# A change to a kernel

A Trainium2 kernel in Tile for eight cores. Each change is traced through the code before it is run; then its result is given, and at the end why.

## The inputs

From the reference program:

~~~python
D_MODEL = 1024
BATCH = 1
SEQ = 256
DEPTH = 2
N_Q_HEADS = 8
N_KV_HEADS = 2
HEAD_DIM = 128
Q_GROUP = N_Q_HEADS // N_KV_HEADS
ATTN_WIDTH = N_Q_HEADS * HEAD_DIM
KV_WIDTH = N_KV_HEADS * HEAD_DIM
ROPE_AXIS_DIM = HEAD_DIM // 2
ROPE_THETA = 10000.0
GRID_W = 64
Q_BLOCK = 128
LRU_WIDTH = D_MODEL
LRU_BLOCKS = 8
LRU_BLOCK_W = LRU_WIDTH // LRU_BLOCKS
CONV_WIDTH = 4
CONV_PAD_LEFT = 2
CONV_PAD_RIGHT = 1
LRU_C = 8.0
N_BRANCHES = 2
IN_WIDTH = ATTN_WIDTH + 2 * KV_WIDTH + 2 * LRU_WIDTH + N_BRANCHES * D_MODEL
D_FF = 2816
N_EXPERTS = 8
TOP_K = 2
EXPERT_FF = 3584
N_DENSE = (DEPTH + 1) // 2
N_MOE = DEPTH // 2
N_MOD = 6
NORM_EPS = 1e-6
kernel_name = "hybrid_rglru_gqa_axialrope_moe_encoder"
~~~

The reference program's inputs, by name, type and shape, before any split over the cores:

~~~text
x: bfloat16 [1, 256, 1024]
c: bfloat16 [1, 1024]
w_mod: bfloat16 [2, 1024, 6144]
b_mod: bfloat16 [2, 6144]
w_in: bfloat16 [2, 1024, 5632]
q_norm_gain: bfloat16 [2, 128]
k_norm_gain: bfloat16 [2, 128]
conv_w: bfloat16 [2, 4, 1024]
conv_b: bfloat16 [2, 1024]
lru_w_a: bfloat16 [2, 2, 8, 128, 128]
lru_b_a: bfloat16 [2, 2, 1024]
lru_w_x: bfloat16 [2, 2, 8, 128, 128]
lru_b_x: bfloat16 [2, 2, 1024]
lru_lambda: bfloat16 [2, 2, 1024]
w_o_attn: bfloat16 [2, 1024, 1024]
w_o_lru: bfloat16 [2, 1024, 1024]
w_out: bfloat16 [2, 1024, 1024]
ffn_w_gate: bfloat16 [1, 1024, 2816]
ffn_w_up: bfloat16 [1, 1024, 2816]
ffn_w_down: bfloat16 [1, 2816, 1024]
router_w: bfloat16 [1, 1024, 8]
router_b: bfloat16 [1, 8]
moe_w_gate: bfloat16 [1, 8, 1024, 3584]
moe_w_up: bfloat16 [1, 8, 1024, 3584]
moe_w_down: bfloat16 [1, 8, 3584, 1024]
final_gain: bfloat16 [1024]
~~~

## The kernel

This version passes the check below. Parts that the changes do not touch are left out, as marked.

~~~python
import math
from contextlib import ExitStack, contextmanager, nullcontext
import numpy as np
import ml_dtypes
import concourse.tile as tile
import concourse.bass as bass
from concourse import mybir
ALL = ("core_a", "core_b", "hbm")
BF = mybir.dt.bfloat16
F32 = mybir.dt.float32
ACT = mybir.ActivationFunctionType
OP = mybir.AluOpType
GROUPS = [list(range(8))]
EPS = 1e-6
P = 128
S = 256
def input_shard_spec():
    return {
        "w_mod": (None, None, ALL),
        "conv_w": (None, None, ALL),
        "conv_b": (None, ALL),
        "lru_w_a": (None, None, ALL, None, None),
        "lru_w_x": (None, None, ALL, None, None),
        "lru_b_a": (None, None, ALL),
        "lru_b_x": (None, None, ALL),
        "lru_lambda": (None, None, ALL),
        "w_o_attn": (None, None, ALL),
        "w_o_lru": (None, None, ALL),
        "w_out": (None, None, ALL),
        "ffn_w_gate": (None, None, ALL),
        "ffn_w_up": (None, None, ALL),
        "ffn_w_down": (None, ALL, None),
        "moe_w_gate": (None, ("core_a",), None, ("core_b", "hbm")),
        "moe_w_up": (None, ("core_a",), None, ("core_b", "hbm")),
        "moe_w_down": (None, ("core_a",), ("core_b", "hbm"), None),
    }
def _consts():
    f = np.arange(32)
    inv = np.exp(-math.log(10000.0) * (2.0 * f / 64)).astype(np.float32)
    t = np.arange(256)
    ang = np.stack([(t // 64)[:, None] * inv, (t % 64)[:, None] * inv], axis=1)
    cos = np.stack([np.cos(ang)] * 2, axis=2).reshape(256, 128)
    sin = np.stack([-np.sin(ang), np.sin(ang)], axis=2).reshape(256, 128)
    cos = cos.reshape(2, 128, 128).transpose(1, 0, 2).reshape(128, 256)
    sin = sin.reshape(2, 128, 128).transpose(1, 0, 2).reshape(128, 256)
    ident = np.eye(128)
    ones = np.ones((128, 128))
    sel = np.zeros((128, 2, 32))
    for p in range(128):
        for tt in range(2):
            sel[p, tt, (p % 16) * 2 + tt] = 1.0
    before = np.triu(np.ones((128, 128)), 1)
    rowc = np.arange(256) + 1
    cb = np.concatenate([ident, ones, sel.reshape(128, 64), before, np.tile(rowc, (128, 1))], axis=1).astype(ml_dtypes.bfloat16)
    iota8 = np.arange(8)
    one4, pw2, e4 = np.ones(4), 2.0 ** np.arange(4), np.arange(4)
    pick_t = np.concatenate([one4 * v for v in (64, 64, 64, 64, 128, 192, 128, 64)])
    pick_w = np.concatenate([pw2, 0 * one4, one4, 0 * one4, one4, 8 * one4, (16 + e4) / 4, -pw2 / 4])
    blk = (np.arange(128)[:, None] % 32 == np.arange(128)[None] % 32) * 1.0
    cf = np.concatenate([ident, np.tile(iota8, (128, 1)), np.full((128, 2), -0.5), blk,
                         np.tile(pick_t, (128, 1)), np.tile(pick_w, (128, 1))], axis=1).astype(np.float32)
    cs = np.concatenate([cos, sin], axis=1).astype(np.float32)
    return cb, cf, cs
def kernel(tc, ins, outs):
    nc = tc.nc
    out = outs[0]
    V, A, G, T, SY = nc.vector, nc.scalar, nc.gpsimd, nc.tensor, nc.sync
    cb_np, cf_np, cs_np = _consts()
    cbd = nc.inline_tensor(cb_np, name="cb_const")
    cfd = nc.inline_tensor(cf_np, name="cf_const")
    csd = nc.inline_tensor(cs_np, name="cs_const")
    pid = nc.partition_id()
    with ExitStack() as es:
        es.enter_context(nc.allow_low_precision("bf16 operands"))
        pa = es.enter_context(tc.sbuf_pool(name="pa", bufs=1, side="left"))
        pp_cm = tc.psum_pool(name="pp", bufs=7)
        ppool = [pp_cm.__enter__()]
        turn = [0, False]
        def ps(shape, dt=F32):
            tag = "ps"
            if turn[1]:
                turn[0] += 1
                tag = ("ps", "psb")[turn[0] % 2]
            return ppool[0].tile(shape, dt, name="ps", tag=tag)
        def warm(a, n):
            jp = ppool[0].tile([P, 256], F32, name="warm", tag="warm", bufs=1)
            for _ in range(n):
                T.matmul(jp[:], ident, a, start=True, stop=True)
        bulk = []
        LAG = 4
        def load(o, i, paced=True, after=None):
            d = SY.dma_start(out=o, in_=i)
            if after is not None:
                tc.add_manual_dep(d.ins, after.ins.name,
                                  mybir.DependencyInfo(mybir.DependencyClass.Sync, mybir.DependencyReason.DATA), reason="pace")
            if paced and len(bulk) >= LAG:
                tc.add_manual_dep(d.ins, bulk[-LAG].ins.name,
                                  mybir.DependencyInfo(mybir.DependencyClass.Sync, mybir.DependencyReason.DATA), reason="pace")
            bulk.append(d)
        pend = []
        def later(o, i):
            pend.append((o, i))
        def feed(n, after):
            for j in range(min(n, len(pend))):
                load(*pend.pop(0), after=after if j == 0 else None)
        open_ = []
        @contextmanager
        def exchange(outs):
            with tc.collective(replica_groups=GROUPS, shared_outs=outs, sems=len(outs)) as cc:
                open_.append((cc, iter(cc.sems)))
                yield
                open_.pop()
        def send(dst, src, **pattern):
            cc, it = open_[-1]
            sem = next(it)
            inc = cc.remote_dma_broadcast_einops(dst, src, remote_sem=sem, **pattern)
            cc.wait_inc(sem, inc, acquire=[dst])
        def all_gather(dst, src):
            send(dst, src, repeat="R p f -> S p R f")
        cb = pa.tile([P, 704], BF, name="cb")
        cf = pa.tile([P, 330], F32, name="cf")
        ident, ones = cb[:, 0:128], cb[:, 128:256]
        sel = cb[:, 256:320].rearrange("p (t m) -> p t m", t=2)
        before, iotaS = cb[:, 320:448], cb[:, 448:704]
        identf, iota8, blk = cf[:, 0:128], cf[:, 128:136], cf[:, 138:266]
        mh_t = pa.tile([P, 2], F32, name="mhalf")
        G.memset(mh_t[:], -0.5)
        mhalf = mh_t[:]
        onesf = pa.tile([P, P], F32, name="onesf")
        G.memset(onesf[:], 1.0)
        modT = [None, pa.tile([P, 8, 6], F32, name="modT1")]
        x3k = pa.tile([P, 8, S], BF, name="x3k")
        rwhl = pa.tile([P, 2, 8, 8], BF, name="rwhl")
        lcst = pa.tile([P, 8], F32, name="lcst")
        sc2p = pa.tile([P, 8], F32, name="sc2p")
        giota = pa.tile([P, 4], F32, name="giota")
        Wg, Wu, Wd = {}, {}, {}
        def moe_tile(pool, e, w):
            d, n = ((Wg, "Wg"), (Wu, "Wu"), (Wd, "Wd"))[w]
            d[e] = pool.tile([P, 7, 1024] if w == 2 else [P, 8, 896], BF, name=f"{n}{e}")
        def moe_load(e, w):
            t = (Wg, Wu, Wd)[w][e]
            src = ins[("moe_w_gate", "moe_w_up", "moe_w_down")[w]][0, e]
            for a in range(0, 8 if w < 2 else 7):
                later(t[:, a], src[a * 128:(a + 1) * 128])
        for e, w in ((0, 0), (0, 1), (0, 2), (1, 0)):
            moe_tile(pa, e, w)
        pw_cm = tc.sbuf_pool(name="pw", bufs=1, side="right")
        pw = pw_cm.__enter__()
        pl_cm = tc.sbuf_pool(name="pl0", bufs=1, side="left")
        pl0 = pl_cm.__enter__()
        pm_cm = tc.sbuf_pool(name="pmod", bufs=1, side="right")
        pmod = pm_cm.__enter__()
        share = {"h0": "T0", "h1": "T1"}
        def tmp(shape, dt, name, bufs=1):
            name = share.get(name, name)
            return pw.tile(shape, dt, name=name, tag=name, bufs=bufs)
        modT[0] = pw.tile([P, 8, 6], F32, name="modT0")
        rb = {0: pw.tile([8, P], BF, name="rowc"), 8: pw.tile([96, P], BF, name="rowb")}
        rows2 = pw.tile([P, P], BF, name="rows2")
        xtok = pw.tile([P, 2, 1024], BF, name="sq", tag="sq")
        wmod = [pmod.tile([P, 8, 768], BF, name=f"wmod{l}") for l in range(2)]
        SY.dma_start(out=rb[0][:], in_=ins["c"].rearrange("o (k p) -> (o k) p", p=P))
        A.dma_start(out=cb[:], in_=cbd[:, :])
        SY.dma_start(out=xtok[:], in_=ins["x"][0].rearrange("(t p) f -> p t f", p=P))
        A.dma_start(out=rb[8][:], in_=ins["b_mod"].rearrange("l (k p) -> (l k) p", p=P))
        for a in range(0, 8, 4):
            load(wmod[0][:, a:a + 4, :], ins["w_mod"][0, a * 128:(a + 4) * 128].rearrange("(k p) f -> p k f", p=P), False)
        for o_, i_ in ((rows2[0:8, :], ins["conv_w"].rearrange("l j f -> (l j) f")),
                       (rows2[8:10, :], ins["conv_b"][:, :]),
                       (rows2[10:14, :], ins["lru_b_a"].rearrange("l d f -> (l d) f")),
                       (rows2[14:18, :], ins["lru_b_x"].rearrange("l d f -> (l d) f")),
                       (rows2[18:22, :], ins["lru_lambda"].rearrange("l d f -> (l d) f"))):
            A.dma_start(out=o_, in_=i_)
        kv = pid // 4
        offs = [pid * 128 + 1536, pid * 128, kv * 128 + 1024, kv * 128 + 1280, pid * 128 + 2560, pid * 128 + 3584, pid * 128 + 4608]
        def load_win(l, w, js):
            for j in js:
                for a in (0, 4):
                    (load if l == 0 else later)(w[:, a:a + 4, j, :], ins["w_in"][l, a * 128:(a + 4) * 128, bass.ds(offs[j], 128)].rearrange("(k p) f -> p k f", p=P))
        def load_wo(l, w):
            for i, n in enumerate(["w_o_attn", "w_o_lru", "w_out"]):
                for a in (0, 4):
                    (load if l == 0 else later)(w[:, i, a:a + 4], ins[n][l, a * 128:(a + 4) * 128].rearrange("(k p) f -> p k f", p=P))
        lruw = []
        def load_lru(l):
            w = pw.tile([P, 4, 128], BF, name=f"lruw{l}")
            (load if l == 0 else later)(w[:, 0:2, :], ins["lru_w_a"][l, :, 0].rearrange("d i j -> i d j"))
            (load if l == 0 else later)(w[:, 2:4, :], ins["lru_w_x"][l, :, 0].rearrange("d i j -> i d j"))
            lruw.append(w)
        win0 = pl0.tile([P, 8, 7, 128], BF, name="win0")
        wo0 = pl0.tile([P, 3, 8, 128], BF, name="wo0")
        wfg = pl0.tile([P, 8, 352], BF, name="wfg")
        wfu = pl0.tile([P, 8, 352], BF, name="wfu")
        wfd = pl0.tile([P, 3, 1024], BF, name="wfd")
        cs = pw.tile([P, 512], F32, name="thr", tag="thr")
        cosR, sinR = cs[:, 0:256], cs[:, 256:512]
        grow = pw.tile([P, 2, 2, 128], BF, name="grow")
        rwt = pw.tile([P, 8, 8], BF, name="rwt")
        rbt = pw.tile([P, 8], BF, name="rbt")
        load_win(0, win0, (0, 1, 2, 3))
        for o_, i_ in ((cs[:], csd[:, :]),
                       (grow[:, 0], ins["q_norm_gain"].rearrange("(o l) d -> o l d", o=1).broadcast_to([P, 2, 128])),
                       (grow[:, 1], ins["k_norm_gain"].rearrange("(o l) d -> o l d", o=1).broadcast_to([P, 2, 128]))):
            SY.dma_start(out=o_, in_=i_)
        SY.dma_start(out=cf[:], in_=cfd[:, :])
        load_lru(0)
        load_win(0, win0, (4, 5, 6))
        load_wo(0, wo0)
        for a in range(0, 8, 2):
            load(wmod[1][:, a:a + 2, :], ins["w_mod"][1, a * 128:(a + 2) * 128].rearrange("(k p) f -> p k f", p=P))
        SY.dma_start(out=rwt[:], in_=ins["router_w"][0].rearrange("(k p) e -> p k e", p=P))
        SY.dma_start(out=rbt[:], in_=ins["router_b"].broadcast_to([P, 8]))
        for a in range(0, 8, 2):
            load(wfg[:, a:a + 2], ins["ffn_w_gate"][0, a * 128:(a + 2) * 128].rearrange("(k p) f -> p k f", p=P))
            load(wfu[:, a:a + 2], ins["ffn_w_up"][0, a * 128:(a + 2) * 128].rearrange("(k p) f -> p k f", p=P))
        load(wfd[:, 0, :], ins["ffn_w_down"][0, 0:128])
        load(wfd[:, 1, :], ins["ffn_w_down"][0, 128:256])
        load(wfd[0:96, 2, :], ins["ffn_w_down"][0, 256:352])
        load_lru(1)
        moe_load(0, 0)
        vecs = pw.tile([P, 104], F32, name="vecs")
        def vec_rows(a, b):
            pr = ps([P, 104], BF)
            T.transpose(pr[:, 0:b - a], rb[a][:], ident[0:b - a, 0:b - a])
            return V.tensor_copy(out=vecs[:, a:b], in_=pr[:, 0:b - a])
        vec_rows(0, 8)
        cth = pw.tile([P, 8], F32, name="cth")
        A.activation(out=cth[:], in_=vecs[:, 0:8], func=ACT.Tanh, scale=0.5)
        cact2 = pw.tile([P, 8], F32, name="cact2")
        V.scalar_tensor_tensor(out=cact2[:], in0=cth[:], scalar=1.0, in1=vecs[:, 0:8], op0=OP.add, op1=OP.mult)
        cact = pw.tile([P, 8, 2], BF, name="cact")
        V.tensor_scalar(out=cact[:, :, 0], in0=cact2[:], scalar1=0.5, scalar2=None, op0=OP.mult)
        cact_last = V.scalar_tensor_tensor(out=cact[:, :, 1], in0=cact2[:], scalar=0.5, in1=cact[:, :, 0], op0=OP.mult, op1=OP.subtract)
        xts = []
        for kk in range(4):
            pt = ps([P, 2, S], BF)
            for i in range(2):
                for t in range(2):
                    k = 2 * kk + i
                    T.transpose(pt[:, i, t * 128:(t + 1) * 128], xtok[:, t, k * 128:(k + 1) * 128], ident)
            xts.append(pt)
        ss0 = pw.tile([P, 2], F32, name="ss0")
        jnk = pw.tile([P, 2, 1024], BF, name="hT", tag="hT")
        A.activation(out=jnk[:, 0], in_=xtok[:, 0], func=ACT.Square, accum_out=ss0[:, 0:1])
        with tc.issue_after(cact_last.ins):
            x_sq = V.scalar_tensor_tensor(out=jnk[:, 1], in0=xtok[:, 1], scalar=1.0, in1=xtok[:, 1], op0=OP.mult, op1=OP.mult, accum_out=ss0[:, 1:2])
        V.tensor_scalar(out=ss0[:], in0=ss0[:], scalar1=1.0 / 1024, scalar2=EPS, op0=OP.mult, op1=OP.add)
        rs0 = pw.tile([P, 2], F32, name="rs0")
        G.tensor_tensor(out=rs0[:], in0=ss0[:], in1=mhalf, op=OP.pow)
        pr2 = ps([P, 22], BF)
        T.transpose(pr2[:], rows2[0:22, :], ident[0:22, 0:22])
        vec2 = pw.tile([P, 22], F32, name="vec2")
        with tc.issue_after(x_sq.ins):
            V.tensor_copy(out=vec2[:], in_=pr2[:])
        lam = vec2[:, 18:22]
        sp_a = pw.tile([P, 4], F32, name="sp_a")
        V.scalar_tensor_tensor(out=sp_a[:], in0=lam, scalar=-1.0, in1=lam, op0=OP.mult, op1=OP.min)
        sp_e = pw.tile([P, 4], F32, name="sp_e")
        A.activation(out=sp_e[:], in_=sp_a[:], func=ACT.Exp)
        sp_l = pw.tile([P, 4], F32, name="sp_l")
        A.activation(out=sp_l[:], in_=sp_e[:], func=ACT.Ln, bias=1.0)
        sp_m = pw.tile([P, 4], F32, name="sp_m")
        V.tensor_scalar(out=sp_m[:], in0=lam, scalar1=-1.0, scalar2=0.0, op0=OP.mult, op1=OP.max)
        hb = pw.tile([P, 8], F32, name="hb")
        V.tensor_scalar(out=hb[:], in0=vec2[:, 10:18], scalar1=0.5, scalar2=None, op0=OP.mult)
        dg0 = pw.tile([P, 2, 128], F32, name="nm_d", tag="nm_d")
# ... lines 268 to 271 left out
        rsb0 = pw.tile([P, S], F32, name="nm_rsb", tag="nm_rsb")
# ... lines 273 to 276 left out
        def do_mod(l):
            mine = pw.tile([P, 6], F32, name=f"modmine{l}")
            half = pw.tile([P, 6], F32, name=f"modhalf{l}")
# ... lines 280 to 291 left out
            s_ = pw.tile([P, 2, 8], F32, name=f"sc_{l}")
# ... lines 293 to 295 left out
            b_ = pw.tile([P, 2, 8], BF, name=f"shb_{l}")
# ... lines 297 to 299 left out
            go = pw.tile([P, 6], F32, name=f"gown{l}")
            V.tensor_copy(out=go[:], in_=mf.rearrange("p (t k) -> p t k", k=8)[:, :, bass.ds(pid, 1)].rearrange("p t o -> p (t o)"))
            gh = pw.tile([P, 2], F32, name=f"gh{l}")
# ... lines 303 to 305 left out
        raws = [pw.tile([P, 8, 6], F32, name=f"modraw{l}") for l in range(2)]
# ... lines 307 to 309 left out
        xnT = pw.tile([P, 8, S], F32, name="agol", tag="agol")
        h0 = pw.tile([P, 8, S], BF, name="hT", tag="hT")
# ... lines 312 to 318 left out
        xown = [pw.tile([P, S], F32, name=f"xown{i}") for i in range(2)]
        diag = pw.tile([P, 2, 4, 128], BF, name="diag")
        gcos = pw.tile([P, 2, 2, 2, 128], F32, name="gcos")
        gsin = pw.tile([P, 2, 2, 2, 128], F32, name="gsin")
        def diags(l):
            for j in range(4):
                (V, G)[l].tensor_scalar(out=diag[:, l, j], in0=ident, scalar1=vec2[:, 4 * l + j:4 * l + j + 1], scalar2=None, op0=OP.mult)
        def tables(l):
            for t in range(2):
                for i in range(2):
                    gr = grow[:, i, l, :]
                    (V, G)[l].tensor_tensor(out=gcos[:, l, t, i], in0=cosR[:, t * 128:(t + 1) * 128], in1=gr, op=OP.mult)
                    (V, G)[l].tensor_tensor(out=gsin[:, l, t, i].rearrange("p (a h f) -> p a h f", a=2, h=2),
                                    in0=sinR[:, t * 128:(t + 1) * 128].rearrange("p (a h f) -> p a h f", a=2, h=2),
                                    in1=gr.rearrange("p (a h f) -> p a h f", a=2, h=2)[:, :, ::-1, :], op=OP.mult)
        cur = [0]
        class Fold:
            def __init__(f, x, l, which):
                f.x, f.sc = x, lambda k: sc[l][:, which, k:k + 1]
                f.h = pw.tile([P, 8, S], BF, name="hT", tag="hT")
                f.sq = pw.tile([P, 8, S], BF, name="sq", tag="sq")
                for kk in range(3):
                    A.activation(out=f.sq[:, 2 * kk:2 * kk + 2], in_=x[:, 2 * kk:2 * kk + 2, :], func=ACT.Square)
                for k in range(8):
                    V.tensor_scalar(out=f.h[:, k], in0=x[:, k, :], scalar1=f.sc(k), scalar2=None, op0=OP.mult)
                    if k == 3:
                        V.tensor_tensor(out=f.sq[:, 6:8], in0=x[:, 6:8, :], in1=x[:, 6:8, :], op=OP.mult)
            def low(f):
                f.lo = pw.tile([P, 8, S], BF, name="hlo", tag="hlo")
                for k in range(8):
                    V.scalar_tensor_tensor(out=f.lo[:, k], in0=f.x[:, k, :], scalar=f.sc(k), in1=f.h[:, k], op0=OP.mult, op1=OP.subtract)
# ... lines 350 to 365 left out
            def rows(f):
                prow = ps([P, S])
                T.matmul(prow[:], onesf[:], f.dg[:].rearrange("p t f -> p (t f)"), start=True, stop=True)
                f.rsb = tmp([P, S], F32, "nm_rsb")
                A.activation(out=f.rsb[:], in_=prow[:], func=ACT.Copy)
                pin = ps([1, S])
                for t in range(2):
                    T.matmul(pin[:, t * 128:(t + 1) * 128], f.inv[:, t:t + 1], identf, start=True, stop=True)
                f.irow = tmp([1, S], BF, "nm_ir")
                A.activation(out=f.irow[:], in_=pin[:], func=ACT.Copy)
        def bias_row(l, which, w, n, name):
            r = pw.tile([1, n], BF, name=name)
            for a in range(0, n, 448):
                b = min(n, a + 448)
                p_ = ps([1, 448])
                for k in range(8):
                    T.matmul(p_[:, 0:b - a], shbf[l][:, which, k:k + 1], w(k)[:, a:b], start=(k == 0), stop=(k == 7))
                V.tensor_copy(out=r[:, a:b], in_=p_[:, 0:b - a])
            return r
        up = [None]
        def update(psum, g, nx):
            src, dst = xown[cur[0]], xown[1 - cur[0]]
            xb = tmp([P, S], BF, "xb")
            up[0] = V.scalar_tensor_tensor(out=xb[:], in0=psum[:], scalar=g, in1=src[:], op0=OP.mult, op1=OP.add)
            V.scalar_tensor_tensor(out=dst[:], in0=psum[:], scalar=g, in1=src[:], op0=OP.mult, op1=OP.add)
            cur[0] = 1 - cur[0]
            all_gather(nx[:], xb[:])
            if nx is x3k:
                gate_row()
            else:
                warm(xb[:], 14)
            return nx
        def gate_row():
            dgg = pw.tile([P, 8, 128], F32, name="hlo", tag="hlo")
            for k in range(8):
                G.tensor_scalar(out=dgg[:, k], in0=identf, scalar1=m1f[:, 40 + k:41 + k], scalar2=None, op0=OP.mult)
            for i in range(2):
                pgr = ps([P, 512])
                T.matmul(pgr[:], onesf[:], dgg[:, 4 * i:4 * i + 4].rearrange("p k f -> p (k f)"), start=True, stop=True)
                A.activation(out=g2row[:, i * 512:(i + 1) * 512], in_=pgr[:], func=ACT.Copy)
        def mixer(l, f, h, hlo, win, wo, brow, middle=None):
            agol = pw.tile([P, 2, 8, S], BF, name="agol", tag="agol")
            ag_m = pw.tile([P, 8, S], BF, name="sq", tag="sq")
            nx = x3k if l == 1 else pw.tile([P, 8, S], BF, name="xT", tag="xT", bufs=2)
            outs_ = [agol[:, 0], agol[:, 1], ag_m[:], nx[:]]
            if l == 0:
                outs_.insert(2, raws[1][:])
            with exchange(outs_):
                return mixer_(l, f, h, hlo, win, wo, brow, middle, agol, ag_m, nx)
        def mixer_(l, f, h, hlo, win, wo, brow, middle, agol, ag_m, nx):
            def proj(i, close=True):
                p_ = ps([P, S])
                for k in range(8):
                    T.matmul(p_[:], win[:, k, i, :], h[:, k, :], start=(k == 0), stop=(f is None and k == 7))
                if close:
                    bias(p_, i)
                return p_
            def bias(p_, i):
                if f is not None:
                    T.matmul(p_[:], brow[:, i * 128:(i + 1) * 128], f.irow[:], start=False, stop=True)
# ... lines 426 to 555 left out
            for o_ in last_tanh + [ex]:
                tc.add_manual_dep(sq_.ins, o_.ins.name, mybir.DependencyInfo(mybir.DependencyClass.NoSync, mybir.DependencyReason.DATA), reason="table order")
# ... lines 558 to 587 left out
        def middle0():
            do_mod(1)
            with tc.issue_after(h_last.ins):
                xot = pw.tile([P, 2, 128], BF, name="xot")
                V.tensor_copy(out=giota[:], in_=iota8[:, bass.ds((pid // 4) * 4, 4)])
                V.tensor_copy(out=xot[:], in_=xtok[:, :, bass.ds(pid * 128, 128)])
                pto = ps([P, S], BF)
                for t in range(2):
                    T.transpose(pto[:, t * 128:(t + 1) * 128], xot[:, t], ident)
                V.tensor_copy(out=xown[0][:], in_=pto[:])
        h0lo = pw.tile([P, 8, S], BF, name="hlo", tag="hlo")
        with tc.issue_after(h_last.ins):
            nsh = pw.tile([P, 8], F32, name="nsh")
# ... lines 601 to 605 left out
        with tc.issue_after(lo_.ins):
            c4 = pw.tile([P, 4], F32, name="c4")
            c4n = pw.tile([P, 4], F32, name="c4n")
# ... lines 609 to 611 left out
            c2 = pw.tile([P, 4], F32, name="c2")
            c2b = pw.tile([P, 4], F32, name="c2b")
# ... lines 614 to 626 left out
        win1 = pb.tile([P, 8, 7, 128], BF, name="win1")
        wo1 = pb.tile([P, 3, 8, 128], BF, name="wo1")
# ... lines 629 to 635 left out
        rwf = pw.tile([P, 8, 8], F32, name="rwf")
# ... lines 637 to 640 left out
        rss = pw.tile([P, 8], F32, name="rss")
# ... lines 642 to 646 left out
        rcv = pw.tile([P, 8, S], BF, name="hlo", tag="hlo")
        x2 = pw.tile([P, 8, S], BF, name="xT", tag="xT", bufs=2)
        ffx = exchange([rcv[:], x2[:]])
        ffx.__enter__()
        hid = pw.tile([P, 3, S], BF, name="fhid")
        gu = []
        def ffn_in(j, br=False):
            w_ = 128 if j < 2 else 96
            for p_, wt, b_ in zip(gu[j], (wfg, wfu), (bfg, bfu)):
                if br:
                    T.matmul(p_[0:w_, :], b_[:, j * 128:j * 128 + w_], f.irow[:], start=False, stop=True)
                else:
                    for k in range(8):
                        T.matmul(p_[0:w_, :], wt[:, k, j * 128:j * 128 + w_], f.h[:, k, :], start=(k == 0), stop=False)
# ... lines 661 to 681 left out
        part = pw.tile([P, 8, S], BF, name="hT", tag="hT")
# ... lines 683 to 702 left out
        g2row = pm1.tile([P, 1024], BF, name="g2row")
# ... lines 704 to 713 left out
        ppool[0] = pp
        turn[1] = True
        pc_ = es.enter_context(tc.sbuf_pool(name="pc", bufs=1, side="left", reuse_waits="tile"))
        def ct(shape, dt, name, bufs=1):
            return pc_.tile(shape, dt, name=name, tag=name, bufs=bufs)
        for e in (2, 3):
            for w in range(3):
                moe_tile(pc_, e, w)
                moe_load(e, w)
        feed(len(pend), up[0])
        xo = ct([P, 8, 32], BF, "xo")
        V.tensor_copy(out=xo[:], in_=x3k[:, :, bass.ds(pid * 32, 32)])
        yr = [ct([P, 2, 512], BF, f"yr{i}") for i in range(2)]
        tail = exchange([yr[0][:], yr[1][:]])
        tail.__enter__()
        xp = x3k[:].rearrange("p k (q t) -> p k t q", t=2)
        pl = ps([P, 2, 8])
        for t in range(2):
            for i in range(2):
                for k in range(8):
                    T.matmul(pl[:, t], xp[:, k, t], rwhl[:, i, k], start=(i == 0 and k == 0), stop=(i == 1 and k == 7))
        ss = ct([P, 2], F32, "ss")
        xtk = ct([P, 2, 1024], BF, "xtk")
        rs = ct([P, 2], F32, "rs")
        pts = []
        for t in range(2):
            p_ = ps([P, 1024], BF)
            for k in range(8):
                T.transpose(p_[:, k * 128:(k + 1) * 128], xp[:, k, t], ident)
            A.activation(out=xtk[:, t], in_=p_[:], func=ACT.Square, accum_out=ss[:, t:t + 1])
            pts.append(p_)
        jp = ps([P, S])
        for _ in range(20):
            T.matmul(jp[:], ident, x3k[:, 0], start=True, stop=True)
        V.tensor_scalar(out=ss[:], in0=ss[:], scalar1=1.0 / 1024, scalar2=EPS, op0=OP.mult, op1=OP.add)
        G.tensor_tensor(out=rs[:], in0=ss[:], in1=mhalf, op=OP.pow)
        for t in range(2):
            A.activation(out=xtk[:, t], in_=pts[t][:], func=ACT.Copy, scale=rs[:, t:t + 1])
        lg = ct([P, 2, 8], F32, "lg")
        m8 = ct([P, 2, 8], F32, "m8")
        ix = ct([P, 2, 8], mybir.dt.uint32, "ix")
        for t in range(2):
            V.scalar_tensor_tensor(out=lg[:, t], in0=pl[:, t], scalar=rs[:, t:t + 1], in1=lcst[:], op0=OP.mult, op1=OP.add)
            V.max(out=m8[:, t], in_=lg[:, t])
            V.max_index(out=ix[:, t], in_max=m8[:, t], in_values=lg[:, t])
        ixf = ct([P, 2, 2], F32, "ixf")
        V.tensor_copy(out=ixf[:], in_=ix[:, :, 0:2])
        hit = ct([P, 2, 2, 4], BF, "hit")
        for i in range(2):
            V.tensor_tensor(out=hit[:, i], in0=giota[:].rearrange("p (o e) -> p o e", o=1).broadcast_to([P, 2, 4]),
                            in1=ixf[:, :, i:i + 1].broadcast_to([P, 2, 4]), op=OP.is_equal)
        M = ct([P, 2, 4], BF, "M")
        V.tensor_tensor(out=M[:], in0=hit[:, 0], in1=hit[:, 1], op=OP.add)
        pcm = ps([P, 3, 4])
        T.matmul(pcm[:, 0], before, M[:, 0], start=True, stop=True)
        T.matmul(pcm[:, 1], ones, M[:, 0], start=True, stop=False)
        T.matmul(pcm[:, 1], before, M[:, 1], start=False, stop=True)
        T.matmul(pcm[:, 2], ones, M[:, 0], start=True, stop=False)
        T.matmul(pcm[:, 2], ones, M[:, 1], start=False, stop=True)
        s1 = ct([P, 2, 4], BF, "s1")
        V.scalar_tensor_tensor(out=s1[:], in0=pcm[:, 0:2], scalar=1.0, in1=M[:], op0=OP.add, op1=OP.mult)
        def bW(a, w):
            return a.rearrange("p t (e o) -> p t e o", o=1).broadcast_to([P, a.shape[1], a.shape[2], w])
        def one_hot(dst, w, first, e0=0, n=4):
            for t in range(2):
                V.tensor_tensor(out=dst[:, t:t + 1], in0=iotaS[:, first:first + w].rearrange("p (o e s) -> p o e s", o=1, e=1).broadcast_to([P, 1, n, w]),
                                in1=bW(s1[:, t:t + 1, e0:e0 + n], w), op=OP.is_equal)
        oh = ct([P, 2, 4, 64], BF, "oh")
        one_hot(oh, 64, 0)
        pick = lambda i: cf[0:1, 266 + 32 * i:298 + 32 * i].rearrange("p (a b e) -> p a b e", a=4, b=2)
        cmp_ = ct([1, 4, 2, 4], F32, "cmp")
        V.tensor_tensor(out=cmp_[:], in0=pcm[0:1, 2:3, :].rearrange("p (o q) e -> p o q e", o=1).broadcast_to([1, 4, 2, 4]), in1=pick(0), op=OP.is_gt)
        V.tensor_tensor(out=cmp_[:], in0=cmp_[:], in1=pick(1), op=OP.mult)
        sm = ct([1, 4], F32, "sm")
        V.reduce_sum(out=sm[:], in_=cmp_[:].rearrange("p a b e -> p a (b e)"), axis=mybir.AxisListType.X)
        nh = ct([1, 1], F32, "nh")
        V.scalar_tensor_tensor(out=nh[:], in0=sm[:, 1:2], scalar=1.5, in1=sm[:, 3:4], op0=OP.is_gt, op1=OP.add)
        V.scalar_tensor_tensor(out=nh[:], in0=sm[:, 2:3], scalar=0.5, in1=nh[:], op0=OP.is_gt, op1=OP.mult)
        V.scalar_tensor_tensor(out=nh[:], in0=nh[:], scalar=4.0, in1=sm[:, 0:1], op0=OP.mult, op1=OP.add)
        V.scalar_tensor_tensor(out=nh[:], in0=sm[:, 2:3], scalar=12.0, in1=nh[:], op0=OP.mult, op1=OP.max)
        il = ct([1, 1], mybir.dt.int32, "il")
        il_ = V.tensor_scalar(out=il[:], in0=nh[:], scalar1=24.0, scalar2=None, op0=OP.min)
        ARMS = 25
        ET = mybir.EngineType
        engs = [ET.PE, ET.Activation, ET.DVE]
        sel_ = nc.values_load(il[0:1, 0:1], engines=engs, min_val=0, max_val=ARMS - 1)
        swi = {g: sel_ for g in engs}
        sh2 = m1f[:, 24:32]
        def gather(dst, hot, after=None):
            n, w = hot.shape[2], hot.shape[3]
            for k in range(8):
                p_ = ps([P, n, w])
                for t in range(2):
                    T.matmul(p_[:].rearrange("p e s -> p (e s)"), xtk[:, t, k * 128:(k + 1) * 128], hot[:, t].rearrange("p e s -> p (e s)"), start=(t == 0), stop=(t == 1))
                o_ = dst[:, k].rearrange("p (e s) -> p e s", e=n)[:, :, 0:w]
                if k % 2 == 0:
                    A.activation(out=o_, in_=p_[:], func=ACT.Identity, scale=sc2p[:, k:k + 1], bias=sh2[:, k:k + 1])
                else:
                    with tc.issue_after(after) if after is not None else nullcontext():
                        V.tensor_scalar(out=o_, in0=p_[:], scalar1=sc2p[:, k:k + 1], scalar2=sh2[:, k:k + 1], op0=OP.mult, op1=OP.add)
        hs = ct([P, 8, 512], BF, "hs")
        gather(hs, oh[:], il_.ins)
        cwo = ct([P, 2, 4, 128], BF, "mt1")
        df = ct([P, 2, 1], F32, "df")
        V.tensor_tensor(out=df[:], in0=m8[:, :, 0:1], in1=m8[:, :, 1:2], op=OP.subtract)
        dth = ct([P, 2, 1], F32, "dth")
        A.activation(out=dth[:], in_=df[:], func=ACT.Tanh, scale=0.5)
        cw = ct([P, 2, 4], F32, "cw")
        with tc.issue_after(il_.ins):
            V.tensor_tensor(out=cw[:], in0=hit[:, 0], in1=hit[:, 1], op=OP.subtract)
        V.tensor_tensor(out=cw[:], in0=cw[:], in1=dth[:].broadcast_to([P, 2, 4]), op=OP.mult)
        V.tensor_tensor(out=cw[:], in0=cw[:], in1=M[:], op=OP.add)
        V.tensor_scalar(out=cw[:], in0=cw[:], scalar1=0.25, scalar2=None, op0=OP.mult)
        with tc.issue_after(il_.ins):
            V.tensor_tensor(out=cwo[:, :, :, 0:64], in0=oh[:], in1=bW(cw[:], 64), op=OP.mult)
        C = ct([P, 5, 2, 128], BF, "C")
        def more(e, first, dst, cdst):
            ohx = ct([P, 2, 1, 64], BF, "ohx")
            one_hot(ohx, 64, first, e, 1)
            V.tensor_tensor(out=cdst, in0=ohx[:, :, 0], in1=bW(cw[:, :, e:e + 1], 64)[:, :, 0], op=OP.mult)
            gather(dst, ohx[:])
        yp = x3k[:].rearrange("p k s -> p (k s)").rearrange("p (t f) -> p t f", t=2)
        def split(n, w):
            m = -(-n // (512 // w))
            return [(n * i // m, n * (i + 1) // m) for i in range(m)]
        def inner(e, he, w):
            hid = ct([P, 7, 128], BF, "hid", 2)
            thb = ct([P, 512], F32, "oh")
            for a, b in split(7, w):
                pg, pu = ps([P, b - a, w]), ps([P, b - a, w])
                for p_, wt in ((pg, Wg), (pu, Wu)):
                    for j in range(a, b):
                        for k in range(8):
                            T.matmul(p_[:, j - a], wt[e][:, k, j * 128:(j + 1) * 128], he[:, k, 0:w], start=(k == 0), stop=(k == 7))
                th = thb[:, 0:(b - a) * w].rearrange("p (j s) -> p j s", s=w)
                A.activation(out=th, in_=pg[:], func=ACT.Tanh, scale=0.5)
                V.scalar_tensor_tensor(out=th, in0=th, scalar=1.0, in1=pg[:], op0=OP.add, op1=OP.mult)
                V.tensor_tensor(out=hid[:, a:b, 0:w], in0=th, in1=pu[:], op=OP.mult)
            return hid
        def down(e, he, w, hid, ys, r0):
            if w == 128:
                for i in range(2):
                    py = ps([P, 4, 128])
                    for j in range(7):
                        T.matmul(py[:], hid[:, j], Wd[e][:, j, i * 512:(i + 1) * 512], start=(j == 0), stop=(j == 6))
                    if i == 0:
                        A.activation(out=ys[:, 0:4], in_=py[:], func=ACT.Copy)
                    else:
                        V.tensor_copy(out=ys[:, 4:8], in_=py[:])
                return
            py = ps([P, 8, w])
            for d in range(8):
                for j in range(7):
                    T.matmul(py[:, d], Wd[e][:, j, d * 128:(d + 1) * 128], hid[:, j, 0:w], start=(j == 0), stop=(j == 6))
            A.activation(out=he[:, :, 0:w], in_=py[:], func=ACT.Copy)
        def turned(e, he, w, hid, ys, r0):
            if w == 128:
                return
            for i in range(2):
                pt = ps([P, 4, 128])
                for d in range(4):
                    T.matmul(pt[r0:r0 + w, d], he[:, 4 * i + d, 0:w], ident, start=True, stop=True, tile_position=(0, r0))
                if i == 0:
                    A.activation(out=ys[r0:r0 + w, 0:4], in_=pt[r0:r0 + w], func=ACT.Copy)
                else:
                    V.tensor_copy(out=ys[r0:r0 + w, 4:8], in_=pt[r0:r0 + w])
        def experts(jobs, accs=None, first=True, last=True):
            units, half, lst = [], None, []
            for i, (e, he, cw_, w, prep) in enumerate(jobs):
                if w == 64 and half is not None:
                    u, r0, half = half, 64, None
                    units[u][2:] = [128, i]
                else:
                    u, r0 = len(units), 0
                    units.append([u, he, w, i])
                    half = u if w == 64 else half
                lst.append((e, he, w, units[u][1], r0, cw_, u, prep))
            n = len(jobs)
            def places():
                pc = {}
                for e, he, w, ys, r0, cw_, u, _ in lst:
                    if r0 == 0:
                        pc[u] = ps([P, 2, 128])
                    for t in range(2):
                        T.matmul(pc[u][r0:r0 + w, t], cw_[:, t], ident, start=True, stop=True, tile_position=(0, r0))
                    if r0 + w == units[u][2]:
                        V.tensor_copy(out=C[0:units[u][2], u], in_=pc[u][0:units[u][2]])
            order = sorted(units, key=lambda v: v[3])
            early = [v for v in order if v[3] <= n - 3]
            def add(v, hf, t):
                u, ys, m, _ = v
                T.matmul(accs[2 * hf + t][:], C[0:m, u, t], ys[0:m, 4 * hf:4 * hf + 4], start=(first and v is order[0]), stop=(last and v is order[-1]))
            def prep(i):
                if i < n and lst[i][7]:
                    lst[i][7]()
            prep(0)
            pipe = []
            for i, (e, he, w, ys, r0, _, _, _) in enumerate(lst):
                pipe.append((e, he, w, inner(e, he, w), ys, r0))
                prep(i + 1)
                if i == 1:
                    places()
                if i > 0:
                    down(*pipe[i - 1])
                if i > 1:
                    turned(*pipe[i - 2])
            accs = accs or [ps([P, 512]) for _ in range(4)]
            for v in early:
                for i in range(4):
                    add(v, i // 2, i % 2)
            down(*pipe[-1])
            turned(*pipe[-2])
            turned(*pipe[-1])
            for hf in range(2):
                for t in range(2):
                    for v in order[len(early):]:
                        add(v, hf, t)
                    if last:
                        V.tensor_tensor(out=yp[:, t, hf * 512:(hf + 1) * 512], in0=accs[2 * hf + t][:], in1=g2row[:, hf * 512:(hf + 1) * 512], op=OP.mult)
        def job(e, w, prepare=True):
            he, c_ = hs[:, :, e * 128:(e + 1) * 128], cwo[:, :, e]
            return (e, he, c_[:, :, 0:w], w, (lambda: more(e, 64, he[:, :, 64:128], c_[:, :, 64:128])) if w == 128 and prepare else None)
        pxq = ps([P, 256])
        for q in range(4):
            for i in range(2):
                T.matmul(pxq[32 * q:32 * q + 32, i * 128:(i + 1) * 128], xo[:, 2 * q + i, :], ident, start=True, stop=True, tile_position=(0, 32 * q))
        xq = ct([P, 256], BF, "xq")
        A.activation(out=xq[:], in_=pxq[:], func=ACT.Copy)
        jp = ps([P, 512])
        for _ in range(8):
            T.matmul(jp[:], ident, xtk[:, 0, 0:512], start=True, stop=True)
        for arm in tc.Switch(swi, ARMS):
            turn[1] = arm < 24
            if arm < 24:
                h = arm % 4
                wide = [(arm >> e) & 1 if arm < 16 else (e == h or arm >= 20) for e in range(4)]
                jobs = [job(e, 128 if wide[e] else 64) for e in range(4)]
                if wide[0] and not wide[1]:
                    jobs[0:2] = jobs[1::-1]
                if arm >= 16:
                    hx, cwx = ct([P, 8, 128], BF, "hx"), ct([P, 2, 64], BF, "xo")
                    i = [j[0] for j in jobs].index(h) + 1
                    jobs.insert(i, (h, hx[:], cwx[:], 64, lambda: more(h, 128, hx[:, :, 0:64], cwx[:])))
                experts(jobs)
            else:
                accs = [pp.tile([P, 512], F32, name="acc", tag="psb") for _ in range(4)]
                experts([job(e, 128) for e in range(4)], accs, True, False)
                oh2 = ct([P, 2, 4, 128], BF, "oh")
                one_hot(oh2, 128, 128)
                V.tensor_tensor(out=cwo[:], in0=oh2[:], in1=bW(cw[:], 128), op=OP.mult)
                gather(hs, oh2[:])
                experts([job(e, 128, False) for e in range(4)], accs, False, True)
        gain = ct([P, 256], BF, "hx")
        for q in range(4):
            SY.dma_start(out=gain[32 * q:32 * q + 32], in_=ins["final_gain"][q * 256:(q + 1) * 256].rearrange("(o f) -> o f", o=1).broadcast_to([32, 256]))
        turn[1] = True
        for hf in range(2):
            send(yr[hf][:], yp[:, :, hf * 512:(hf + 1) * 512], rearrange="R (S b) t f -> S (R b) t f")
        tail.__exit__(None, None, None)
        pf = ps([P, 256])
        T.matmul(pf[:], ident, xq[:], start=True, stop=False)
        for q in range(4):
            for t in range(2):
                T.matmul(pf[32 * q:32 * q + 32, :], sel[:, t, :], yr[q // 2][:, t, (q % 2) * 256:(q % 2) * 256 + 256], start=False, stop=(t == 1), tile_position=(0, 32 * q))
        st = ct([P, 1], F32, "st")
        junk = ct([P, 512], F32, "mt1")[:, 0:256]
        A.activation(out=junk, in_=pf[:], func=ACT.Square, accum_out=st[:])
        prf = ps([P, 1])
        T.matmul(prf[:], blk, st[:], start=True, stop=True)
        rf = ct([P, 1], F32, "rf")
        V.tensor_scalar(out=rf[:], in0=prf[:], scalar1=1.0 / 1024, scalar2=EPS, op0=OP.mult, op1=OP.add)
        G.tensor_tensor(out=rf[:], in0=rf[:], in1=mhalf[:, 0:1], op=OP.pow)
        fo = ct([P, 5, 2, 128], BF, "C")[:, 0:1].rearrange("p a b c -> p (a b c)")
        V.scalar_tensor_tensor(out=fo, in0=pf[:], scalar=rf[:], in1=gain[:], op0=OP.mult, op1=OP.mult)
        fall = Wg[3][:, 0:8, 0:256]
        with exchange([fall]):
            all_gather(fall, fo)
        o_ = out[0].rearrange("(r p) (q f) -> q p r f", p=32, q=4)
        for q in range(4):
            (SY, A)[q % 2].dma_start(out=o_[q], in_=fall[32 * q:32 * q + 32])
~~~

## The check

Each version is built for the chip and then run in the instruction-level simulator with its race detector on. The run must end, and the outputs must be finite and agree with the reference within bounds. A version can fail by a data race, a semaphore race, a deadlock, NaN or inf, wrong values, a read of memory that it has not written, or a refusal by the build. The simulator fills memory that was never written with NaN and refuses most reads of bytes that still belong to an earlier tile. Tile gives a tile its slot at its first write; tiles of one tag take their slots in the order in which the code first writes them, while other ready work may be reordered; a deadlock over slots is found when the kernel is built.

## Change 1, to the kernel above

~~~diff
--- before.py
+++ after.py
@@ -54,7 +54,7 @@
     cb = np.concatenate([ident, ones, sel.reshape(128, 64), before, np.tile(rowc, (128, 1))], axis=1).astype(ml_dtypes.bfloat16)
     iota8 = np.arange(8)
     one4, pw2, e4 = np.ones(4), 2.0 ** np.arange(4), np.arange(4)
-    pick_t = np.concatenate([one4 * v for v in (64, 64, 64, 64, 128, 192, 128, 64)])
+    pick_t = np.concatenate([one4 * v for v in (-1, 64, -1, 64, 128, 192, 128, -1)])
     pick_w = np.concatenate([pw2, 0 * one4, one4, 0 * one4, one4, 8 * one4, (16 + e4) / 4, -pw2 / 4])
     blk = (np.arange(128)[:, None] % 32 == np.arange(128)[None] % 32) * 1.0
     cf = np.concatenate([ident, np.tile(iota8, (128, 1)), np.full((128, 2), -0.5), blk,
~~~

### Trace

1. One hunk, in `_consts`: `pick_t`, the first 32 of the last 64 columns of `cf_np`, gets groups (-1, 64, -1, 64, 128, 192, 128, -1) for (64, 64, 64, 64, 128, 192, 128, 64). Shape, dtype, tags, banks and semaphores are unchanged. The one reader is `pick(0)`, which feeds the `is_gt` into `cmp_`.

2. Layout. `cf` has 128+8+2+128+32+32 = 330 columns, so `pick(0)` is 266:298, seen as a=4, b=2, e=4. Thresholds per (a,b) are: a0 (-1, 64), a1 (-1, 64), a2 (128, 192), a3 (128, -1). Weights are: a0 (pw2, 0), a1 (1, 0), a2 (1, 8), a3 ((16+e)/4, -pw2/4). The three altered groups are those with the wide mask, the wide count and the mask subtraction. Counts are at least 0, so `is_gt` -1 always holds.

3. Arm arithmetic. sm0 = 15, sm1 = 4, and sm3 = sum over counts above 128 of (16+e)/4, minus 15/4.
With no count above 128, sm2 = 0, the product is 0, and nh = 15.
With one count in 129..192 at expert e: nh = 1 + (16+e)/4 - 15/4 = (5+e)/4; times 4 plus 15 gives 20+e.
With two such experts, 12*2 = 24; with one above 192, sm2 is 9 and 108 clips to 24.
All values are exact quarters, within 0..24. The selected arms have enough capacity, so dispatch alone introduces no lost token. Arms 0..14 and 16..19 are never entered now.

4. Build side. `for arm in tc.Switch(swi, ARMS)` emits the same 25 arms, and only data differs. A slot deadlock, a space shortage or an illegal operand cannot arise from this constant. What changes is which arm executes, so arm 15 deserves a trace.

5. Arm 15: `wide` is all true and the swap is skipped. There are four jobs of w = 128, each with a prep that calls `more(e, 64, he[:, :, 64:128], c_[:, :, 64:128])`. Units are 0..3, r0 = 0, and `C` holds 5 units. `split(7, 128)` gives (0,3), (3,7); [P,4,128] F32 is 2 KiB, one bank. `thb` takes tag "oh", whose earlier tile was last read before the Switch. `ohx` selects ranks 65..128 with `iotaS[:, 64:128]`. These close.

6. Question: is every column of `cwo` written before `places()` reads it? Before the Switch only `out=cwo[:, :, :, 0:64]` is written. Columns 64:128 of expert e come solely from that expert's `more`, through `cdst`.
Trips of `experts`: before the loop `prep(0)` writes expert 0. At i=0 comes `inner(0)`, then `prep(1)`. At i=1 comes `inner(1)`, then `prep(2)`, then `if i == 1: places()`. `prep(3)` comes only at i=2.

7. `places` loops over all of `lst` at i=1. For expert 3 it issues `T.matmul(pc[u][r0:r0 + w, t], cw_[:, t], ident, ...)` with w = 128, reading `cwo[:, t, 3, 0:128]`. Its upper 64 columns have no writer yet. Tile takes dependencies in program order, so the later `cdst` write becomes a write after this read. Reordering cannot place it earlier.

8. Could another writer have filled those bytes? Tag "mt1" holds `cwo` first, and `junk` only after the Switch. Arm 24's whole-`cwo` write lies in another arm, after its own `places`. No memset exists. The bytes are either never written, and then hold the simulator's NaN fill, or left from an earlier pool's tile; here a read of either fails the check.

9. Why could the unaltered thresholds avoid it? An arm below 16 has prep at index 3 only when bit 3 is set. With experts 3 and 7 at 64 tokens or fewer, `cw_` for index 3 is `c_[:, :, 0:64]`, which is written. The changed thresholds force bit 3 on every core.

10. The other reachable arms. In 20..23 there are five jobs, and those at indices 3 and 4 are prepared at i=2 and i=3, after `places`. In arm 24 the first `experts` call has the same order as arm 15. Every reachable arm meets the early read.

11. Weighing: selector arithmetic and capacity are sound, and the build is untouched. The certain fault is the read of expert 3's upper weights before `more` writes them, met on any schedule. If it were let through, NaN or wrong combining weights in `C` would follow, but the read comes first. The forecast is a read of unwritten or foreign bytes.

Verdict before the run: it reads memory that it has not written, or goes out of bounds (chance of passing: 14 in 100).

### Result

The version read memory that it had not written, or went out of bounds.

~~~text
concourse.bass_interp.WorkerFailure: Worker process crashed during simulation: 1 (exit code 1), 2 (exit code 1), 3 (exit code 1), 4 (exit code 1), 5 (exit code 1), 6 (exit code 1), 7 (exit code 1), 8 (exit code 1)
Worker 1 raised RuntimeError: Attempt to read data for sbuf tensor mt1_1702 (id: 229) accessed memory that's potentially conflicting with
- gth_1378 (line 157, id: 197)
(The other workers' errors are in this exception's `raised`, and on stderr.)
~~~

## Trying a fix

Steps 6 to 8 already found this fault. `mt1_1702` is `cwo`, tagged "mt1"; `gth_1378` with line 157 is the earlier tile, from `tmp` in pool `pw`. `places()` must follow `prep(n - 1)`, which runs at `i == n - 2`; this covers four and five jobs alike.

~~~diff
--- before.py
+++ after.py
@@ -912,5 +912,5 @@
                 pipe.append((e, he, w, inner(e, he, w), ys, r0))
                 prep(i + 1)
-                if i == 1:
+                if i == n - 2:
                     places()
                 if i > 0:
~~~

With four jobs `places()` now comes after `prep(3)`, with five after `prep(4)`, so every `cdst` write precedes its read. `C` is first read after the loop, still later. The tiles inside `places()` number the same and are released there; the turn between "ps" and "psb" can move, for them and for the tiles in between, which brings a small risk of a slot deadlock. Surplus one-hot columns carry zero weight, so arm 15 should give right values. A fault in a formerly unused arm remains possible. Chance of passing: 90 in 100.

The patched version passed the check.

The run confirms that the moved `places()` gives right values in whichever arms it took; those are not printed, and the patched version was not run on a chip. It cures the fault and keeps the whole change. It gives up the early start of `places` beside later `prep` calls; where the last job has a `prep`, `n - 2` is the earliest iteration at which all weights are written, while arms whose last job has none, such as 0 to 7 and 16 to 18, could call `places` earlier. The slot deadlock feared in the forecast did not arise, since all 25 arms were built.

## Why change 1 failed

The rule is the checker's: it refuses most reads of bytes that still belong to an earlier tile, and this matmul's read is one of them. In the passing kernel arms 8 to 15 and 18 to 24, which prepare a job at index 3 or later, held the same order. That it passed suggests that none of them was selected, though the counts are not printed.

A chip would be harmed if such an arm ran: by the code, stale bytes would enter `C` as combining weights and then the accumulated sums (not run).

The trace in hindsight. Steps 6 to 8 decided it, and they hold. The message settles step 8's doubt between never written and left over: the bytes were an earlier tile's. Which arm ran is not printed; by step 10 each reachable one has the early read.

The recounted numbers hold: 330 columns in `cf`; nh = 15, 20+e, or 24 after the clip; five jobs in arms 20 to 23.

Step 9's condition, experts 3 and 7 at 64 tokens or fewer, rests on counts that are not printed. It is also incomplete, since it covers only arms below 16: under the unaltered thresholds arms 18, 20 to 22 and 24 can be taken with that expert at 64 tokens or fewer, and they too prepare index 3 after `places`. The patched version orders all of these arms correctly by the code.

To carry over. When a change to selector constants makes other Switch arms run, trace those arms for their own write-before-read order: here, whether each job's `prep` precedes the one `places` that reads all jobs' weights.
